# A change to a kernel

A Trainium2 kernel in raw Bass. Each change is traced through the code before it is run; then its result is given, and at the end why.

## The inputs

From the reference program:

~~~python
D_MODEL = 1024
BATCH = 1
SEQ = 512
DEPTH = 2
GRID_W = 64
CTX_LEN = 256
N_MIXERS = 3
N_MOD = 9
D_FF = 2816
EPS = 1e-6
N_FOURIER_GROUPS = 4
D_CONV = D_MODEL
CONV_K = 31
N_HEADS = 16
HEAD_DIM = D_MODEL // N_HEADS
WIN_R = 8
WIN_C = 16
Q_BLOCK_C = 16
K_BAND_C = 32
N_COL_BLOCKS = GRID_W // Q_BLOCK_C
NEG_INF = -1e30
N_LAYERS_A = len(range(0, DEPTH, N_MIXERS))
N_LAYERS_B = len(range(1, DEPTH, N_MIXERS))
N_LAYERS_C = len(range(2, DEPTH, N_MIXERS))
kernel_name = "hybrid_fnet_conformer_natten_prefix_dit"
_drawn_inputs = setup_inputs
def setup_inputs(seed: int = 0) -> dict:
    key = jax.random.key(seed)
    ks = jax.random.split(key, 24)
    D = D_MODEL
    def nrm(k, shape, s):
        return jax.random.normal(k, shape, jnp.float32) * s
    return {
        "x": nrm(ks[0], (BATCH, SEQ, D), 1.0),
        "c": nrm(ks[1], (BATCH, D), 1.0),
        "ctx": nrm(ks[2], (BATCH, CTX_LEN, D), 1.0),
        "c_ctx": nrm(ks[3], (D,), 1.0),
        "w_mod": nrm(ks[4], (DEPTH, D, N_MOD * D), 0.5 * D ** -0.5),
        "b_mod": nrm(ks[5], (DEPTH, N_MOD * D), 0.02),
        "w_ff_in": nrm(ks[6], (DEPTH, 2, D, 2 * D_FF), D ** -0.5),
        "w_ff_out": nrm(ks[7], (DEPTH, 2, D_FF, D), D_FF ** -0.5),
        "fnet_w_out": nrm(ks[8], (N_LAYERS_A, D, D), D ** -0.5),
        "fnet_b_out": nrm(ks[9], (N_LAYERS_A, D), 0.02),
        "conv_w_in": nrm(ks[10], (N_LAYERS_B, D, 2 * D_CONV), D ** -0.5),
        "conv_b_in": nrm(ks[11], (N_LAYERS_B, 2 * D_CONV), 0.02),
        "conv_w_dw": nrm(ks[12], (N_LAYERS_B, CONV_K, D_CONV), CONV_K ** -0.5),
        "conv_b_dw": nrm(ks[13], (N_LAYERS_B, D_CONV), 0.02),
        "conv_ln_g": 1.0 + nrm(ks[14], (N_LAYERS_B, D_CONV), 0.02),
        "conv_ln_b": nrm(ks[15], (N_LAYERS_B, D_CONV), 0.02),
        "conv_w_out": nrm(ks[16], (N_LAYERS_B, D_CONV, D), D_CONV ** -0.5),
        "conv_b_out": nrm(ks[17], (N_LAYERS_B, D), 0.02),
        "na_w_qkv": nrm(ks[18], (N_LAYERS_C, D, 3 * D), D ** -0.5),
        "na_q_gain": 1.0 + nrm(ks[19], (N_LAYERS_C, HEAD_DIM), 0.02),
        "na_k_gain": 1.0 + nrm(ks[20], (N_LAYERS_C, HEAD_DIM), 0.02),
        "na_rpb": nrm(ks[21], (N_LAYERS_C, N_HEADS, 2 * WIN_R - 1, 2 * WIN_C - 1), 0.1),
        "na_w_o": nrm(ks[22], (N_LAYERS_C, D, D), D ** -0.5),
    }
def setup_inputs(seed=0):
    import zlib
    import numpy as np
    out = dict(_drawn_inputs(seed))
    spreads = {}
    factors = {'fnet_b_out': 8.0,
     'conv_b_in': 8.0,
     'conv_b_dw': 8.0,
     'conv_ln_g': 8.0,
     'conv_ln_b': 8.0,
     'conv_b_out': 8.0}
    for name, (base, spread) in spreads.items():
        noise = np.random.default_rng([zlib.crc32(name.encode()), seed]).standard_normal(out[name].shape)
        drawn = base * np.exp(spread * noise) if base else spread * noise
        out[name] = __import__('jax').numpy.asarray(drawn.astype(out[name].dtype))
    for name, factor in factors.items():
        out[name] = (out[name] * factor).astype(out[name].dtype)
    return out
~~~

## The kernel

This version passes the check below. Parts that the changes do not touch are left out, as marked.

~~~python
from contextlib import ExitStack
import numpy as np
import concourse.bass as bass
from concourse import mybir
F32 = mybir.dt.float32
F32R = mybir.dt.float32r
ALU = mybir.AluOpType
ACT = mybir.ActivationFunctionType
P = 128
EPS = 1e-6
N_GROUPS = 4
def hybrid_backbone(nc, x, c, w_mod, b_mod, w_ff_in, w_ff_out, fnet_w_out, fnet_b_out, conv_w_in,
                    conv_b_in, conv_w_dw, conv_b_dw, conv_ln_g, conv_ln_b, conv_w_out, conv_b_out,
                    dft_pair, dft_tail, out):
    T = x.shape[1]
    D = x.shape[2]
    KD = D // P
    TC = T // P
    FF = w_ff_out.shape[2]
    NI = FF // (2 * P)
    TAPS = conv_w_dw.shape[1]
    HALO = TAPS // 2
    NV = 9
    MU = 512
    UC = MU // P
    NMU = NV * D // MU
    GW = D // N_GROUPS
    assert T == 512 and D == 1024 and FF == NI * 2 * P and NI % 2 == 1 and GW == 2 * P
    HEAD = 4
    ROWS = 2 * NMU
    HEAD_ROW = ROWS - HEAD
    FF_UNIT0 = [HEAD, HEAD + NI + 1, HEAD + 2 * (NI + 1), None]
    UNIT_STEPS = [NI - 1, NI - 1, 2 * NMU - FF_UNIT0[2] - 2]
    LOOP_STEPS = [4, 4, 2, 4]
    assert NI == 11 and UNIT_STEPS[2] == 6
# ... lines 36 to 39 left out
    POOL_TAPS = [list(range(e, e + p)) for e, p in SPLIT]
    DVE_TAPS = [list(range(e + p, TAPS)) for e, p in SPLIT]
    assert sum(e - NE for e, _ in SPLIT) <= 13
    def before(ch, taps, less=0):
# ... lines 44 to 46 left out
    FF_PHASE = [FFA, FFB, FFC, FFD]
# ... lines 48 to 55 left out
    for ph, f in ((FFA, 0), (FNET, None), (FFB, 1), (FFC, 2), (CONV, None), (FFD, 3)):
        nxt = ph + 1
        if f is not None:
# ... lines 59 to 74 left out
    PAIR = {FFA: 0, FNET: NI, FFB: NI + 3, FFC: 2 * NI + 3, CONV: 3 * NI + 3, FFD: 3 * NI + 9}
    TAIL = {FFA: 0, FNET: NI, FFB: NI + 1, FFC: 2 * NI + 1, FFD: 3 * NI + 1}
    HB = {"x": 0, FFA: KD}
# ... lines 78 to 84 left out
    NORM_PROJ = {2: FNET, 6: CONV}
    HALF_ADDS = KD - 2
    HT = T // 2
    HALF = [slice(0, HT), slice(HT, T)]
    def last_round_h(f):
        return HB[FF_PHASE[f]] + KD * (NI - 1)
    def h_ready(n, hf, o):
        if n in NORM_FF:
            return last_round_h(NORM_FF[n]) + KD * hf + o + 1
        first = HB[NORM_PROJ[n]]
        return first + o + 1 if o < KD - 2 else first + KD - 2 + 2 * hf + (o - KD + 2) + 1
    MOD_CALLS = [(0, 2, 0), (2, 4, HEAD), (4, NI + 3, HEAD + 2), (NI + 3, NI + 5, NI + 5),
                 (NI + 5, 2 * NI + 4, NI + 7), (2 * NI + 4, 2 * NMU - 2, 2 * NI + 6)]
    MOD_T_BANK = [0, 6, 0, 6, 0, 0]
    GATE_MOD = [3, 5, 6, 7]
# ... lines 100 to 102 left out
    OUT_ORDER = [(2 * hf + t, half) for hf in range(2) for half in range(2) for t in range(2)]
    OUT_BY_ACT = [0, 1, 2, 3, 5, 7]
    ctx = ExitStack()
    with ctx:
        def sb(name, shape, dt=F32):
            return ctx.enter_context(nc.sbuf_tensor(name, shape, dt))
        def sem(name):
            return ctx.enter_context(nc.semaphore(name))
        h = sb("h", [P, KD, T])
        a_hi = sb("a_hi", [P, KD, T], F32R)
        a_lo = sb("a_lo", [P, KD, T], F32R)
        p_hi = sb("p_hi", [P, 2, 2, T], F32R)
        p_lo = sb("p_lo", [P, 2, 2, T], F32R)
# ... lines 116 to 119 left out
        raw_mod = sb("raw_mod", [P, 2, 4, MU])
        mod_acc = sb("mod_acc", [P, MU])
        mod_acc_hi = sb("mod_acc_hi", [P, MU], F32R)
        mod_acc_lo = sb("mod_acc_lo", [P, MU], F32R)
        tmp_a = sb("tmp_a", [P, 2, T])
        tmp_b = sb("tmp_b", [P, 2, T])
        tmp_c = sb("tmp_c", [P, 2, T])
        sq_sum = sb("sq_sum", [P, T])
        u_pad = sb("u_pad", [P, 3, T + 2 * HALO])
# ... lines 129 to 139 left out
        silu_c = sb("silu_c", [P, KD])
# ... lines 141 to 146 left out
        vec_rows = tmp_c[0:64, 1, 0:P]
        bmod_rows = tmp_c[0:NV * KD, 0, 0:2 * P].rearrange("k (l p) -> k l p", l=2)
        wdw_rows = raw_down[0:TAPS, 0:KD]
        y_conv = raw_mod[:].rearrange("p a b n -> p (a b) n")
        y_hi = p_hi[:].rearrange("p a b n -> p (a b) n")
        y_lo = p_lo[:].rearrange("p a b n -> p (a b) n")
        extra_taps = [tmp_b[:].rearrange("p a n -> p (a n)")[:, m * P:(m + 1) * P] for m in range(8)]
        extra_taps += [mod_acc[:, m * P:(m + 1) * P] for m in range(4)] + [tap_last[:]]
        pool_acc = tmp_c
        pool_term = raw_down[:].rearrange("p a n -> p (a n)").rearrange("p (s n) -> p s n", s=TERMS)
        diag = tmp_b[:, 0].rearrange("p (t n) -> p t n", t=TC)
        x_rows = raw_mod[:].rearrange("p a b n -> p (a b n)").rearrange("p (t d) -> p t d", t=TC)
        out_rows = [raw_pair[s][:].rearrange("p a b n -> p (a b n)").rearrange("p (t d) -> p t d", t=TC)
                    for s in range(2)]
        slot_rows = [raw_pair[s][:].rearrange("p a b n -> p (a b n)").rearrange("p (k n) -> p k n", k=KD)
                     for s in range(2)]
        head_rows = [slot_rows[1], slot_rows[1], slot_rows[0], raw_mod[:].rearrange("p a b n -> p (a b) n")]
        C_COL, B_IN, B_DW, LN_G, LN_B, B_OUT, B_FNET = 0, 8, 24, 32, 40, 48, 56
        ps = [ctx.enter_context(nc.psum_tensor(f"bank{b}", [P, 512], F32)) for b in range(8)]
        TOK_BANK, RSTD_BANK, MEAN_BANK, MOD_BANK, Y_SUM_BANK = 4, 5, 6, 7, 7
        HEAD_BANK = {2: 2, 3: 3}
        HALF_BANK = {1: (3, 5), 2: (4, 5), 3: (3, 5), 4: (3, 5), 6: (4, 5)}
        def tok_bank(n, hf):
            return ps[HALF_BANK[n][hf]][:, 0:2]
        def half_tmp(k):
# ... lines 172 to 177 stand in the diff
        s_x_in = sem("x_loaded")
        s_head_in = [sem(f"head_half_loaded{n}") for n in range(2 * HEAD)]
        s_pair_in = [sem(f"pair_loaded{s}") for s in range(2)]
        s_down_in = sem("down_loaded")
        s_mod_in = [sem(f"mod_half_loaded{n}") for n in range(2)]
        s_out = sem("out_stored")
        s_const = sem("constants_ready")
        s_c_t = sem("c_transposed")
        s_vec_t = sem("vec_transposed")
        s_vec = sem("vec_ready")
        s_silu_c = sem("silu_c_ready")
        s_take = sem("chunk_for_h_ready")
        s_h = sem("h_chunk_updated")
# ... lines 191 to 196 stand in the diff
        s_mod_split = sem("mod_split_ready")
        s_mod_sum = sem("mod_summed")
        s_mod_row = sem("mod_rows_updated")
        s_mod_t = sem("mod_transposed")
        s_mod = sem("mod_ready")
        s_gate = sem("gate_ready")
        s_gu = sem("gate_up_ready")
        s_silu = sem("silu_ready")
        s_prod = sem("product_ready")
        s_p_hi = sem("p_hi_ready")
        s_p = sem("p_ready")
        s_center = sem("centered_ready")
        s_sq = sem("square_ready")
        s_sq_sum = sem("squares_added")
        s_tok = sem("token_sums")
        s_std = sem("token_std")
        s_rstd = sem("token_rstd")
        s_diag = sem("diag_ready")
        s_rb = sem("rstd_broadcast")
        s_t = sem("normed_ready")
        s_a_hi = sem("a_hi_ready")
        s_a_full = sem("a_full_ready")
        s_a = sem("a_ready")
        s_half_sq = [sem(f"half_square_ready{hf}") for hf in range(2)]
        s_half_add = [sem(f"half_squares_added{hf}") for hf in range(2)]
# ... lines 222 to 263 left out
        def _(sp):
# ... lines 265 to 283 left out
            def mod_unit(layer, col):
                v = w_mod[layer].rearrange("(k p) n -> p k n", p=P)
                return [v[:, 4 * half:4 * half + 4, bass.ds(col, MU)] for half in range(2)]
            def mod_loads(unit, layer, col):
                for half, src in enumerate(mod_unit(layer, col)):
                    sp.wait_ge(s_mod_mac, unit * 8 - 24 + 4 * (half + 1))
                    sp.dma_start(raw_mod[:, half], src).then_inc(s_mod_in[half], 16)
            for t in range(TC):
                sp.dma_start(x_rows[:, t], x[0, t * P:(t + 1) * P, :]).then_inc(s_x_in, 16)
            def head_load(unit):
                for half, src in enumerate(mod_unit(0, unit * MU)):
                    sp.dma_start(head_rows[unit][:, 4 * half:4 * half + 4], src).then_inc(
                        s_head_in[2 * unit + half], 16)
# ... lines 297 to 300 left out
            sp.wait_ge(s_mod_mac, KD)
# ... lines 302 to 305 left out
            for half, src in enumerate(mod_unit(0, HEAD * MU)):
                sp.dma_start(raw_mod[:, half], src).then_inc(s_mod_in[half], 16)
            sp.wait_ge(s_mod_mac, 2 * KD)
# ... lines 309 to 311 left out
            def ff_step(f, i, unit, layer, col, load_up):
                if load_up is not None:
# ... lines 314 to 322 left out
                if unit is not None:
                    mod_loads(unit, layer, col)
            def feed_forward(f, next_pairs):
                first = PAIR[FF_PHASE[f]]
                u0 = FF_UNIT0[f]
                if u0 is not None:
                    layer, j0 = layer_unit(u0 + 1)
                    ff_step(f, 0, u0 + 1, layer, j0 * MU, lambda: ff_pair(f, 2, first + 2))
                    layer, j0 = layer_unit(u0 + 2)
                    mod_loads(u0 + 2, layer, j0 * MU)
                    layer, j0 = layer_unit(u0 + 3)
                else:
                    ff_step(f, 0, None, 0, 0, lambda: ff_pair(f, 2, first + 2))
                def step(i, odd, with_unit):
                    load_up = lambda: ff_pair(f, i + 2, first + 3 + odd)
                    if with_unit:
                        ff_step(f, i, i + (u0 + 2), layer, i * MU + (j0 - 1) * MU, load_up)
                    else:
                        ff_step(f, i, None, 0, 0, load_up)
                with sp.Fori(0, LOOP_STEPS[f]) as r:
                    for odd in range(2):
                        step(r * 2 + (1 + odd), odd, f < 3)
                for i in range(1 + 2 * LOOP_STEPS[f], NI - 2):
                    step(i, (i - 1) % 2, i < UNIT_STEPS[f])
                for n, i in enumerate((NI - 2, NI - 1)):
                    load_up = next_pairs[n] if next_pairs else None
                    if f < 2:
                        unit = u0 + 2 + i
# ... lines 351 to 381 left out
            for n, (t, half) in enumerate(OUT_ORDER):
                sp.wait_ge(s_out_row, n + 1)
                sp.dma_start(out[0, t * P:(t + 1) * P, half * 512:(half + 1) * 512],
                             out_rows[0][:, t, half * 512:(half + 1) * 512]).then_inc(s_out, 16)
            sp.wait_ge(s_out, 16 * 2 * TC)
        @block.gpsimd
        def _(pool):
            pool.memset(ident[:], 0.0).then_inc(s_const, 1)
            pool.memset(ones[:], 1.0).then_inc(s_const, 1)
            pool.memset(mean_w[:], 1.0 / D).then_inc(s_const, 1)
            pool.memset(eps_col[:], EPS).then_inc(s_const, 1)
            pool.memset(u_pad[:], 0.0).then_inc(s_const, 1)
            pool.memset(ones_r[:].bitcast(F32), 1.0).then_inc(s_const, 1)
            pool.memset(mod_rows[:], 0.0).then_inc(s_const, 1)
            pool.wait_ge(s_const, 7)
            pool.affine_select(out=ident[:], in_=ident[:], compare_op=ALU.not_equal, fill=1.0, base=0,
                               pattern=[[-1, P]], channel_multiplier=1).then_inc(s_const, 1)
            def square_add(n, hf, o):
                hs, r = HALF[hf], HN.index(n)
                pool.wait_ge(s_half_sq[hf], KD * r + o + 1)
                if o == 1:
                    pool.tensor_tensor(sq_sum[:, hs], tmp_a[:, 0, hs], tmp_a[:, 1, hs],
                                       ALU.add).then_inc(s_half_add[hf], 1)
                else:
                    pool.wait_ge(s_half_add[hf], HALF_ADDS * r + o - 1)
                    pool.tensor_tensor(sq_sum[:, hs], sq_sum[:, hs], tmp_a[:, o % 2, hs],
                                       ALU.add).then_inc(s_half_add[hf], 1)
            def ff_square_adds(n):
                for hf in range(2):
                    for o in range(1, KD - 1):
                        square_add(n, hf, o)
            def project_square_adds(n):
                for o in range(1, KD - 2):
                    for hf in range(2):
# ... lines 416 to 424 stand in the diff
                acc = pool_acc[:, ch % 2]
                for j in range(len(POOL_TAPS[ch]) - 1):
                    term = before(ch, POOL_TAPS) + j + 1
                    pool.wait_ge(s_term, term + 1)
                    if j == 0:
                        if ch >= 2:
                            pool.wait_ge(s_tap, before(ch - 2, DVE_TAPS) + 2)
                        pool.tensor_tensor(acc, pool_term[:, (term - 1) % TERMS], pool_term[:, term % TERMS],
                                           ALU.add).then_inc(s_pool_tap, 1)
                    else:
                        pool.wait_ge(s_pool_tap, adds)
                        pool.tensor_tensor(acc, acc, pool_term[:, term % TERMS], ALU.add).then_inc(s_pool_tap, 1)
                    adds += 1
            project_square_adds(6)
        @block.scalar
        def _(act):
            def pair_hi(unit, pair, j):
                b = unit[0]
                act.wait_ge(s_pair_in[pair % 2], 32 * (pair // 2 + 1))
                act.activation(w_hi[b][:], raw_pair[pair % 2][:, :, j, :], ACT.Copy).then_inc(s_w_hi[b], 1)
            def down_hi(b, loads):
                act.wait_ge(s_down_in, loads)
                act.activation(w_hi[b][:], raw_down[:], ACT.Copy).then_inc(s_w_hi[b], 1)
            def mod_hi(unit, sum_before=False):
                act.wait_ge(s_mod_mac, unit * 8 + 8)
                if sum_before:
                    act.wait_ge(s_mod_sum, unit)
                act.activation(mod_acc_hi[:], mod_acc[:], ACT.Copy).then_inc(s_mod_hi, 1)
# ... lines 453 to 498 left out
            def ff_norm(n, layer, v, next_hi_unit, among=None):
# ... lines 500 to 512 left out
                if among is None:
# ... lines 514 to 550 left out
            def gated(f, i, ch, par):
                silu(f, i, ch)
                product_hi(f, i, ch, par)
# ... lines 554 to 556 left out
            def product_hi(f, i, ch, par):
                act.wait_ge(s_prod, i * 2 + (2 * NI * f + ch + 1))
                act.activation(p_hi[:, par, ch], tmp_b[:, ch], ACT.Copy).then_inc(s_p_hi, 1)
            def next_hi(f, i, ch, par):
                pair = PAIR[FF_PHASE[f]] + par + 1
                act.wait_ge(s_pair_in[pair % 2], (i - par) * 16 + 32 * (pair // 2 + 1))
                b = UP[f][ch][0]
                act.activation(w_hi[b][:], raw_pair[pair % 2][:, :, ch, :], ACT.Copy).then_inc(s_w_hi[b], 1)
            def ff_step(f, i, par, unit, last_step, next_unit):
# ... lines 566 to 569 left out
                if unit is not None and sum_first:
                    mod_hi(unit, sum_before=True)
                gated(f, i, 0, par)
                if last_step:
                    down_hi(DOWN_LAST[f][0], 16 * (TAIL[FF_PHASE[f]] + NI))
                else:
                    next_hi(f, i, 0, par)
                if unit is not None and not sum_first:
                    mod_hi(unit)
                gated(f, i, 1, par)
                if not last_step:
                    next_hi(f, i, 1, par)
                elif next_unit is not None:
                    pair_hi(next_unit[0], next_unit[1], 0)
            def feed_forward(f, next_unit):
                u0 = FF_UNIT0[f]
# ... lines 586 to 588 left out
                if u0 is not None:
                    mod_hi(u0 - 2)
# ... lines 591 to 593 left out
                if u0 is not None:
                    mod_hi(u0 - 1, sum_before=True)
                def step(i, par, with_unit):
                    ff_step(f, i, par, i + (u0 - 1) if with_unit else None, isinstance(i, int) and i == NI - 1,
                            next_unit)
                step(1, 1, f < 3)
                with act.Fori(0, LOOP_STEPS[f]) as r:
                    for odd in range(2):
                        step(r * 2 + (2 + odd), odd, f < 3)
                for i in range(2 + 2 * LOOP_STEPS[f], NI):
                    step(i, i % 2, f < 3 and i <= UNIT_STEPS[f])
# ... lines 605 to 612 left out
            act.activation(silu_c[:], ps[MOD_BANK][:, C_COL:C_COL + KD], ACT.Silu).then_inc(s_silu_c, 1)
# ... lines 614 to 616 left out
            act.wait_ge(s_mod, 2)
# ... lines 618 to 661 left out
            for ch in range(KD):
# ... lines 663 to 669 left out
                for j, tap in enumerate(POOL_TAPS[ch]):
                    term = before(ch, POOL_TAPS) + j
                    if term >= TERMS:
                        old = term - TERMS
                        c0 = max(k for k in range(ch + 1) if before(k, POOL_TAPS) <= old)
                        act.wait_ge(s_pool_tap, before(c0, POOL_TAPS, 1) + max(old - before(c0, POOL_TAPS), 1))
                    act.activation(pool_term[:, term % TERMS], u_pad[:, ch % 3, tap:tap + T], ACT.Identity,
# ... lines 677 to 694 left out
            for n, (t, half) in enumerate(OUT_ORDER):
                if n in OUT_BY_ACT:
# ... lines 697 to 699 left out
                    act.activation(out_rows[0][:, t, half * 512:(half + 1) * 512],
                                   ps[n % 4][:], ACT.Copy).then_inc(s_out_row, 1)
        @block.vector
        def _(dve):
            def pair_lo(unit, pair, j):
                b, use = unit
                dve.wait_ge(s_w_hi[b], use + 1)
                dve.tensor_tensor(w_lo[b][:], raw_pair[pair % 2][:, :, j, :], w_hi[b][:].bitcast(F32),
                                  ALU.subtract).then_inc(s_w[b], 1)
            def down_lo(unit):
                b, use = unit
                dve.wait_ge(s_w_hi[b], use + 1)
                dve.tensor_tensor(w_lo[b][:], raw_down[:], w_hi[b][:].bitcast(F32),
                                  ALU.subtract).then_inc(s_w[b], 1)
            def mod_mac(unit, half_ready, rows):
                for k in range(KD):
                    if k % 4 == 0:
                        half_ready(k // 4)
                    if k == 0:
                        if isinstance(unit, int) and unit > 0:
                            dve.wait_ge(s_mod_split, unit)
                        dve.tensor_scalar(mod_acc[:], rows(k), silu_c[:, 0:1], None,
                                          ALU.mult).then_inc(s_mod_mac, 1)
                    else:
                        dve.wait_ge(s_mod_mac, unit * 8 + k)
                        dve.scalar_tensor_tensor(out=mod_acc[:], in0=rows(k), scalar=silu_c[:, k:k + 1],
                                                 in1=mod_acc[:], op0=ALU.mult,
                                                 op1=ALU.add).then_inc(s_mod_mac, 1)
            def mod_lo(unit):
# ... lines 729 to 740 stand in the diff
                    dve.wait_ge(s_mod_row, unit)
                dve.scalar_tensor_tensor(out=mod_rows[:], in0=ps[MOD_BANK][0:ROWS, :],
                                         scalar=ident[0:ROWS, bass.ds(unit, 1)], in1=mod_rows[:],
                                         op0=ALU.mult, op1=ALU.add).then_inc(s_mod_row, 1)
            def mod_columns(call):
                dve.wait_ge(s_mod_t, call + 1)
                row_range_columns(call, *MOD_CALLS[call])
                if call == 0:
                    row_range_columns(call, ROWS - 2, ROWS, 2)
            def row_range_columns(call, row0, row1, unit0):
                n = row1 - row0
                cols = [v[:].rearrange("p l n -> p (l n)")[:, unit0 * UC:(unit0 + n) * UC].rearrange(
# ... lines 753 to 760 stand in the diff
                q = n // 5
                dve.wait_ge(s_sq, KD * q + o + 1)
                if o == 1:
                    dve.tensor_tensor(sq_sum[:], tmp_a[:, 0], tmp_a[:, 1], ALU.add).then_inc(s_sq_sum, 1)
                else:
                    dve.wait_ge(s_sq_sum, ADDS * q + o - 1)
                    dve.tensor_tensor(sq_sum[:], sq_sum[:], tmp_a[:, o % 2], ALU.add).then_inc(s_sq_sum, 1)
            def token_rstd(n):
                q = n // 5
                dve.wait_ge(s_std, q + 1)
                dve.reciprocal(tok_rstd[:], tok_std[:]).then_inc(s_rstd, 1)
                dve.wait_ge(s_rstd, q + 1)
                for t in range(TC):
                    dve.tensor_scalar(diag[:, t], ident[:], tok_rstd[:, t:t + 1], None,
                                      ALU.mult).then_inc(s_diag, 1)
            def normed(n, src, after=()):
                q = n // 5
                def lo(k):
                    dve.wait_ge(s_a_full, KD * q + k + 1)
                    dve.tensor_tensor(a_lo[:, k], tmp_c[:, k % 2], a_hi[:, k].bitcast(F32),
                                      ALU.subtract).then_inc(s_a, 1)
                    for at, work in after:
                        if at == k:
                            work()
                dve.wait_ge(s_rb, q + 1)
                for k in range(KD):
                    if k >= 2:
                        dve.wait_ge(s_a_full, KD * q + k - 1)
                    dve.tensor_tensor(tmp_b[:, k % 2], src[:, k], ps[RSTD_BANK][:], ALU.mult).then_inc(s_t, 1)
# ... lines 790 to 792 left out
            def half_rstd(n, hf):
# ... lines 794 to 798 left out
                for t in range(2 * hf, 2 * hf + 2):
                    dve.tensor_scalar(diag[:, t], ident[:], tok_rstd[:, t:t + 1], None,
                                      ALU.mult).then_inc(s_half_diag[hf], 1)
            def half_normed(n, hf, k, layer, v):
                hs, r = HALF[hf], HN.index(n)
                if k == 0:
                    dve.wait_ge(s_half_rb[hf], r + 1)
                    dve.wait_ge(s_mod, NORM_MOD[r])
# ... lines 807 to 811 left out
                dve.scalar_tensor_tensor(out=half_tmp(k)[:, hs], in0=h[:, k, hs],
                                         scalar=mod[:, layer, (v + 1) * KD + k:(v + 1) * KD + k + 1],
                                         in1=sq_sum[:, hs] if copied else rstd_bank(n, hf), op0=ALU.mult, op1=ALU.mult).then_inc(s_half_t[hf], 1)
            def half_lo(n, hf, k, layer, v):
                hs = HALF[hf]
                dve.wait_ge(s_half_hi[hf], KD * HN.index(n) + k + 1)
                dve.scalar_tensor_tensor(out=a_lo[:, k, hs], in0=half_tmp(k)[:, hs],
                                         scalar=mod[:, layer, v * KD + k:v * KD + k + 1],
                                         in1=a_hi[:, k, hs].bitcast(F32), op0=ALU.add,
                                         op1=ALU.subtract).then_inc(s_half_a[hf], 1)
# ... lines 822 to 827 left out
            def ff_norm(n, layer, v, call, next_lo_unit, among=None):
# ... lines 829 to 844 left out
                if among is None:
# ... lines 846 to 859 left out
                among()
                half_chunks(n, 0, range(6, 8), layer, v)
                half_chunks(n, 1, range(6, 8), layer, v)
            def gated(f, i, ch, par):
                gate_product(f, i, ch)
                product_lo(f, i, ch, par)
            def gate_product(f, i, ch):
                dve.wait_ge(s_silu, i * 2 + (2 * NI * f + ch + 1))
                dve.tensor_tensor(tmp_b[:, ch], tmp_a[:, ch], ps[2 * ch + 1][:], ALU.mult).then_inc(s_prod, 1)
            def product_lo(f, i, ch, par):
                dve.wait_ge(s_p_hi, i * 2 + (2 * NI * f + ch + 1))
                dve.tensor_tensor(p_lo[:, par, ch], tmp_b[:, ch], p_hi[:, par, ch].bitcast(F32),
                                  ALU.subtract).then_inc(s_p, 1)
            def flush(f, done, d):
                dve.wait_ge(s_take, done * KD + (HB[FF_PHASE[f]] + d + 1))
                dve.scalar_tensor_tensor(out=h[:, d], in0=ps[4 + d % 4][:], scalar=half_gate[:, f, d:d + 1],
                                         in1=h[:, d], op0=ALU.mult, op1=ALU.add).then_inc(s_h, 1)
            def flush_half(f, hf, d):
                hs = HALF[hf]
                dve.wait_ge(s_take, last_round_h(f) + KD * hf + d + 1)
                dve.scalar_tensor_tensor(out=h[:, d, hs], in0=ps[4 + d % 4][:, hs], scalar=half_gate[:, f, d:d + 1],
                                         in1=h[:, d, hs], op0=ALU.mult, op1=ALU.add).then_inc(s_h, 1)
            def next_lo(f, i, ch, par):
                b, use = UP[f][ch]
                pair_lo((b, i + (use + 1)), PAIR[FF_PHASE[f]] + par + 1, ch)
            def ff_step(f, i, par, unit, last_step, next_unit, after_down):
# ... lines 886 to 902 stand in the diff
                for d in range(KD):
                    flush(f, i - 1, d)
                if not last_step:
                    next_lo(f, i, 1, par)
                elif next_unit is not None:
# ... lines 908 to 927 stand in the diff
                    if f < 2:
                        mod_columns(1 + 2 * f)
                    la, v = f // 2, 2 if f % 2 == 0 else 8
                    dve.wait_ge(s_mod, GATE_MOD[f])
                    dve.tensor_scalar(half_gate[:, f], mod[:, la, v * KD:(v + 1) * KD], 0.5, None,
                                      ALU.mult).then_inc(s_gate, 1)
                    dve.wait_ge(s_gate, f + 1)
                def step(i, par, with_unit, after_down=None):
                    ff_step(f, i, par, i + (u0 - 1) if with_unit else None, isinstance(i, int) and i == NI - 1,
                            next_unit, after_down)
                step(1, 1, f < 3, gate_columns)
                with dve.Fori(0, LOOP_STEPS[f]) as r:
                    for odd in range(2):
                        step(r * 2 + (2 + odd), odd, f < 3)
                for i in range(2 + 2 * LOOP_STEPS[f], NI):
                    step(i, i % 2, f < 3 and i <= UNIT_STEPS[f])
            def project(n, layer, v, after, first_lo_unit):
                ph = NORM_PROJ[n]
                def update(e):
                    o, hf = PROJ[e]
                    d, hs = WO_ORDER[o], slice(0, T) if hf is None else HALF[hf]
                    dve.wait_ge(s_take, HB[ph] + e + 1)
                    dve.scalar_tensor_tensor(out=h[:, d, hs], in0=ps[o % 4][:, hs],
                                             scalar=mod[:, layer, 5 * KD + d:5 * KD + d + 1], in1=h[:, d, hs],
                                             op0=ALU.mult, op1=ALU.add).then_inc(s_h, 1)
                for o in range(KD - 2):
# ... lines 954 to 973 left out
            def add_mixer_bias(layer, col):
                dve.wait_ge(s_mod, (4, 7)[layer])
                dve.tensor_tensor(mix_bias[:, layer], mod[:, layer, 5 * KD:6 * KD], vecs[:, col:col + KD],
                                  ALU.mult).then_inc(s_bias, 1)
                dve.wait_ge(s_bias, (KD + 1) * layer + 1)
                for d in range(KD):
                    dve.tensor_scalar(h[:, d], h[:, d], mix_bias[:, layer, d:d + 1], None,
                                      ALU.add).then_inc(s_bias, 1)
# ... lines 982 to 988 left out
            def head_mac(unit):
                def ready(half):
                    dve.wait_ge(s_head_in[2 * unit + half], 16)
                mod_mac(unit, ready, lambda k: head_rows[unit][:, k])
            def head_row(unit):
# ... lines 994 to 998 left out
                dve.scalar_tensor_tensor(out=mod_rows[:], in0=ps[HEAD_BANK[unit]][0:ROWS, :],
                                         scalar=ident[0:ROWS, HEAD_ROW + unit:HEAD_ROW + unit + 1],
                                         in1=mod_rows[:], op0=ALU.mult, op1=ALU.add).then_inc(s_head_row, 1)
# ... lines 1002 to 1004 left out
            mod_lo(0)
# ... lines 1006 to 1009 left out
            mod_lo(1)
# ... lines 1011 to 1018 left out
            for v in range(NV):
                dve.tensor_scalar(bmv[:, :, v], bm[:, :, v], 1.0 if v % 3 == 1 else 0.0, None,
                                  ALU.add).then_inc(s_vec, 1)
# ... lines 1022 to 1028 left out
            def spectrum_lo(g):
                for t in range(TC):
                    dve.wait_ge(s_y_hi, TC * g + t + 1)
                    dve.tensor_tensor(y_lo[:, t], ps[t][:], y_hi[:, t].bitcast(F32), ALU.subtract).then_inc(s_y, 1)
# ... lines 1033 to 1035 left out
            for g in range(N_GROUPS):
                if g + 1 < N_GROUPS:
                    spectrum_lo(g + 1)
                for cc in range(2):
                    dve.wait_ge(s_f_hi, 2 * g + cc + 1)
                    dve.tensor_tensor(a_lo[:, 2 * g + cc], ps[SEQ_BANKS[g][cc]][:], a_hi[:, 2 * g + cc].bitcast(F32),
                                      ALU.subtract).then_inc(s_f, 1)
# ... lines 1043 to 1055 left out
            for ch in range(KD + 1):
                if ch < KD:
# ... lines 1058 to 1060 left out
                    dve.scalar_tensor_tensor(out=u_pad[:, ch % 3, HALO:HALO + T], in0=ps[2 * (ch % 2)][:],
                                             scalar=vecs[:, B_IN + ch:B_IN + ch + 1], in1=tmp_a[:, ch % 2],
                                             op0=ALU.add, op1=ALU.mult).then_inc(s_u, 1)
# ... lines 1064 to 1073 left out
                for j, tap in enumerate(DVE_TAPS[c1]):
                    src, w = u_pad[:, c1 % 3, tap:tap + T], wdw[:, c1, tap:tap + 1]
                    if j == 0 and apart:
                        dve.tensor_scalar(even, src, w, None, ALU.mult).then_inc(s_tap, 1)
# ... lines 1078 to 1088 left out
                    dve.scalar_tensor_tensor(out=dst, in0=src, scalar=w, in1=acc, op0=ALU.mult,
                                             op1=ALU.add).then_inc(s_tap, 1)
                dve.wait_ge(s_tap, taps + n_taps)
                if apart:
                    dve.tensor_tensor(y_conv[:, c1], y_conv[:, c1], even, ALU.add).then_inc(s_merge, 1)
                    dve.wait_ge(s_merge, c1 + 1)
                    dve.wait_ge(s_pe_tap, c1 + 1)
                dve.tensor_tensor(y_conv[:, c1], y_conv[:, c1], bank, ALU.add).then_inc(s_merge, 1)
                if c1 >= 1:
# ... lines 1098 to 1100 left out
                    dve.tensor_tensor(sq_sum[:] if apart else ps[Y_SUM_BANK][:],
                                      y_conv[:, 0] if c1 == 1 else ps[Y_SUM_BANK][:], y_conv[:, c1],
                                      ALU.add).then_inc(s_y_sum, 1)
# ... lines 1104 to 1106 left out
            for d in range(KD):
                dve.tensor_tensor(y_conv[:, d], y_conv[:, d], ps[MEAN_BANK][:],
                                  ALU.subtract).then_inc(s_center, 1)
# ... lines 1110 to 1122 left out
            for n, (t, half) in enumerate(OUT_ORDER):
                if n not in OUT_BY_ACT:
                    dve.wait_ge(s_out_t, n + 1)
                    dve.wait_ge(s_out_row, n)
                    dve.tensor_copy(out_rows[0][:, t, half * 512:(half + 1) * 512],
                                    ps[n % 4][:]).then_inc(s_out_row, 1)
        @block.tensor
        def _(pe):
# ... lines 1131 to 1134 left out
            def mod_sum(unit):
                pe.wait_ge(s_mod_split, unit + 1)
                pe.matmul(ps[MOD_BANK][0:ROWS, :], ones_r[:], mod_acc_hi[:], start=True, stop=False,
                          skip_group_check=True)
                pe.matmul(ps[MOD_BANK][0:ROWS, :], ones_r[:], mod_acc_lo[:], start=False, stop=True,
                          skip_group_check=True).then_inc(s_mod_sum, 1)
# ... lines 1141 to 1147 left out
            def head_sum(unit):
                for half in range(2):
                    pe.wait_ge(s_head_in[2 * unit + half], 16)
                    for k in range(4 * half, 4 * half + 4):
                        ins = pe.matmul(ps[HEAD_BANK[unit]][0:ROWS, :], silu_c[:, k:k + 1].to_broadcast([P, ROWS]),
# ... lines 1153 to 1205 left out
            def first_two(units, n, done):
                for hf in range(2):
                    for ch, (b, use) in enumerate(units):
                        if hf == 0:
                            pe.wait_ge(s_w[b], use + 1)
                        ins = in_half(b, 2 * ch, n, hf, ch == 0)
                        if hf == 1:
                            ins.then_inc(done, 1)
            def in_chunk(b, banks, waits_a, done):
                for k in range(KD):
                    if waits_a:
                        pe.wait_ge(s_a_hi, k + 1)
                    for s in range(2):
                        tile_hi, tile_lo = w_hi[b][:, s * KD + k], w_lo[b][:, s * KD + k]
                        pe.matmul(ps[banks + s][:], tile_hi, a_hi[:, k], start=k == 0, stop=False,
                                  skip_group_check=True)
                        pe.matmul(ps[banks + s][:], tile_lo, a_hi[:, k], start=False, stop=False,
                                  skip_group_check=True)
                    if waits_a:
                        pe.wait_ge(s_a, k + 1)
                    for s in range(2):
                        ins = pe.matmul(ps[banks + s][:], w_hi[b][:, s * KD + k], a_lo[:, k], start=False,
                                        stop=k == KD - 1, skip_group_check=True)
                ins.then_inc(done, 1)
            def up(f, i, ch, waits_a):
                b, use = UP[f][ch]
                pe.wait_ge(s_w[b], i + (use + 1))
# ... lines 1233 to 1239 stand in the diff
                for d in range(KD):
                    if d >= 4:
# ... lines 1242 to 1247 stand in the diff
                        ins = product(ps[4 + d % 4][:], w_hi[b][:, j * KD + d], w_lo[b][:, j * KD + d],
                                      p_hi[:, par, j], p_lo[:, par, j], j == 0, j == 1)
                    ins.then_inc(s_take, 1)
            def feed_forward(f, n):
                u0 = FF_UNIT0[f]
                if f == 0:
                    up(f, 0, 0, True)
                    up(f, 0, 1, False)
                else:
                    first_two(UP[f], n, s_gu)
                if u0 is not None:
                    pe.wait_ge(s_mod_row, u0 - 2)
                    mod_sum(u0 - 2)
                def step(i, par, with_unit, late_unit=False):
                    up(f, i, 0, False)
                    if late_unit:
                        pe.wait_ge(s_mod_row, u0 - 1)
                        mod_sum(u0 - 1)
                        if f < 2:
                            mod_transpose(1 + 2 * f)
                    up(f, i, 1, False)
                    unit = None
                    if with_unit:
                        unit = i + (u0 - 1)
                        if late_unit:
                            pe.wait_ge(s_mod_row, u0)
# ... lines 1274 to 1280 stand in the diff
                        step(r * 2 + (2 + odd), odd, f < 3)
                for i in range(2 + 2 * LOOP_STEPS[f], NI):
                    step(i, i % 2, f < 3 and i <= UNIT_STEPS[f])
                b, use = DOWN_LAST[f]
                pe.wait_ge(s_w[b], use + 1)
                pe.wait_ge(s_p, 2 * NI * (f + 1))
            def last_down(f, hf, ds):
                hs, b = HALF[hf], DOWN_LAST[f][0]
                for d in ds:
                    pe.wait_ge(s_h, last_round_h(f) + KD * hf + d - 3)
                    for j in range(2):
                        ins = product(ps[4 + d % 4][:, hs], w_hi[b][:, j * KD + d], w_lo[b][:, j * KD + d],
                                      p_hi[:, 0, j, hs], p_lo[:, 0, j, hs], j == 0, j == 1)
                    ins.then_inc(s_take, 1)
            def last_round(f, n):
                last_down(f, 0, range(4))
                mod_transpose(2 if f == 0 else 3 + f)
                last_down(f, 0, range(4, KD))
                last_down(f, 1, range(4))
                half_sums(n, 0)
                last_down(f, 1, range(4, 6))
                half_spread(n, 0)
                last_down(f, 1, range(6, KD))
            def project(uses, order_waits, n):
                first = HB[NORM_PROJ[n]]
                for e, (o, hf) in enumerate(PROJ):
                    b, use = uses[o // 2]
                    hs, dd = slice(0, T) if hf is None else HALF[hf], o % 2
                    if dd == 0 and hf != 1:
                        pe.wait_ge(s_w[b], use + 1)
                    if o >= 4:
                        pe.wait_ge(s_h, first + (o - 3 if hf != 1 else e - 1))
# ... lines 1313 to 1401 left out
            def conv_taps(ch):
# ... lines 1403 to 1406 left out
                for j, tap in enumerate(PE_TAPS[ch]):
                    pe.wait_ge(s_diag_tap, before(ch, PE_TAPS) + j + 1)
                    ins = pe.matmul(ps[4 + ch % 2][:], tap_matrix(ch, j), u_pad[:, ch % 3, tap:tap + T],
# ... lines 1410 to 1428 left out
            def out_transpose(n):
                t, half = OUT_ORDER[n]
                pe.wait_ge(s_h, last_round_h(3) + KD * (n // 4) + 4 * half + 4)
                if n >= 4:
                    pe.wait_ge(s_out_row, n - 3)
                for j in range(4):
                    ins = pe.transpose(ps[n % 4][:, j * P:(j + 1) * P], h[:, 4 * half + j, t * P:(t + 1) * P], ident[:])
# ... lines 1436 to 1443 left out
def dft_tables(T, D):
# ... lines 1445 to 1448 left out
    ks = np.arange(T)
    ang = 2 * np.pi * ((ks[:, None] * ks[None, :]) % T) / T
    seq = np.concatenate([np.cos(ang), -np.sin(ang)], axis=1) / np.sqrt(T)
    unit0 = np.zeros((P, 16, P))
    unit0[:, :8] = chan.reshape(2, P, 4, P).transpose(1, 0, 2, 3).reshape(P, 8, P)
    rows = seq.reshape(T // P, P, 2 * T).transpose(1, 0, 2)
# ... lines 1455 to 1478 left out
~~~

## The check

Each version is built for the chip and then run in the instruction-level simulator with its race detector on. The run must end, and the outputs must be finite and agree with the reference within bounds. A version can fail by a data race, a semaphore race, a deadlock, NaN or inf, wrong values, a read of memory that it has not written, or a refusal by the build. The simulator fills memory that was never written with NaN and refuses most reads of bytes that still belong to an earlier tile.

## Change 1, to the kernel above

~~~diff
--- before.py
+++ after.py
@@ -172,6 +172,7 @@
             return (tmp_b if k % 4 < 2 else tmp_c)[:, k % 2]
         def rstd_bank(n, hf):
             return ps[HALF_BANK[n][hf]][:, HT:T]
+        mod_term = u_pad[:, 0:2, HALO:HALO + T]
         SEQ_BANKS = [(4, 6)] * (N_GROUPS - 1) + [(1, 2)]
         s_c_in = sem("c_loaded")
         s_vec_in = sem("vec_loaded")
@@ -191,6 +192,7 @@
         s_w_hi = [sem(f"w_hi_ready{b}") for b in range(3)]
         s_w = [sem(f"w_ready{b}") for b in range(3)]
         s_mod_mac = sem("mod_accumulated")
+        s_mod_term = sem("mod_term_ready")
         s_head_sum = sem("head_summed")
         s_head_row = sem("head_rows_updated")
         s_mod_hi = sem("mod_hi_ready")
@@ -416,9 +418,40 @@
                         square_add(n, hf, o)
                 for hf in range(2):
                     square_add(n, hf, KD - 2)
+            def mod_unit(unit):
+                loads = unit * 16 + 16 * (3 - HEAD)
+                def term(j):
+                    if j % 4 == 0:
+                        pool.wait_ge(s_mod_in[j // 4], loads)
+                    if j >= 3:
+                        pool.wait_ge(s_mod_mac, unit * 8 + j - 1)
+                    pool.tensor_scalar(mod_term[:, j % 2], raw_mod[:, j // 4, j % 4], silu_c[:, j:j + 1], None,
+                                       ALU.mult).then_inc(s_mod_term, 1)
+                pool.wait_ge(s_mod_in[0], loads)
+                pool.wait_ge(s_mod_split, unit)
+                pool.tensor_scalar(mod_acc[:], raw_mod[:, 0, 0], silu_c[:, 0:1], None,
+                                   ALU.mult).then_inc(s_mod_mac, 1)
+                term(1)
+                for j in range(1, KD):
+                    if j + 1 < KD:
+                        term(j + 1)
+                    pool.wait_ge(s_mod_term, unit * 7 + j - 14)
+                    pool.wait_ge(s_mod_mac, unit * 8 + j)
+                    pool.tensor_tensor(mod_acc[:], mod_acc[:], mod_term[:, j % 2], ALU.add).then_inc(s_mod_mac, 1)
+                pool.wait_ge(s_mod_hi, unit + 1)
+                pool.wait_ge(s_mod_sum, unit)
+                pool.tensor_tensor(mod_acc_lo[:], mod_acc[:], mod_acc_hi[:].bitcast(F32),
+                                   ALU.subtract).then_inc(s_mod_split, 1)
+            def ff_units(f):
+                first = FF_UNIT0[f] - 2
+                for unit in range(first, first + UNIT_STEPS[f] + 2):
+                    mod_unit(unit)
+            ff_units(0)
             ff_square_adds(1)
             project_square_adds(2)
+            ff_units(1)
             ff_square_adds(3)
+            ff_units(2)
             ff_square_adds(4)
             adds = 0
             for ch in range(KD):
@@ -729,12 +762,6 @@
                 dve.wait_ge(s_mod_hi, unit + 1)
                 dve.tensor_tensor(mod_acc_lo[:], mod_acc[:], mod_acc_hi[:].bitcast(F32),
                                   ALU.subtract).then_inc(s_mod_split, 1)
-            def mod_half_ready(loads):
-                def ready(half):
-                    dve.wait_ge(s_mod_in[half], loads)
-                return ready
-            def ring_rows(k):
-                return raw_mod[:, k // 4, k % 4]
             def mod_row(unit):
                 dve.wait_ge(s_mod_sum, unit + 1)
                 if not isinstance(unit, int) or unit > 0:
@@ -753,8 +780,6 @@
                     "p (u c) -> p c u", c=UC) for v in (mod, bmod)]
                 src = ps[MOD_T_BANK[call]][:, 0:UC * ROWS].rearrange("p (c u) -> p c u", c=UC)[:, :, row0:row1]
                 dve.tensor_tensor(cols[0], src, cols[1], ALU.add).then_inc(s_mod, 1)
-            def ring_mac(unit):
-                mod_mac(unit - 2, mod_half_ready(16 * (unit - HEAD + 1)), ring_rows)
             def square_add(n, o):
                 if o == 0:
                     return
@@ -886,17 +911,11 @@
                 down_lo((DOWN[f][0], i + (DOWN[f][1] - 1)))
                 if after_down is not None:
                     after_down()
-                if unit is not None:
-                    mod_mac(unit, mod_half_ready(i * 16 + 16 * (FF_UNIT0[f] - HEAD + 2)), ring_rows)
-                if unit is not None and after_down is not None:
-                    mod_lo(unit)
                 gated(f, i, 0, par)
                 if last_step:
                     down_lo(DOWN_LAST[f])
                 else:
                     next_lo(f, i, 0, par)
-                if unit is not None and after_down is None:
-                    mod_lo(unit)
                 gated(f, i, 1, par)
                 if unit is not None:
                     mod_row(unit)
@@ -908,20 +927,13 @@
                     pair_lo(next_unit[0], next_unit[1], 0)
             def feed_forward(f, next_unit):
                 u0 = FF_UNIT0[f]
-                if u0 is not None:
-                    ring_mac(u0)
                 gate_product(f, 0, 0)
                 next_lo(f, 0, 0, 0)
-                if u0 is not None:
-                    mod_lo(u0 - 2)
                 product_lo(f, 0, 0, 0)
-                if u0 is not None:
-                    mod_mac(u0 - 1, mod_half_ready(16 * (u0 + 2 - HEAD)), ring_rows)
                 gated(f, 0, 1, 0)
                 next_lo(f, 0, 1, 0)
                 if u0 is not None:
                     mod_row(u0 - 2)
-                    mod_lo(u0 - 1)
                 def gate_columns():
                     if u0 is not None:
                         mod_row(u0 - 1)
@@ -1233,7 +1245,7 @@
                 if not (isinstance(i, int) and i == 0):
                     pe.wait_ge(s_prod, i * 2 + (2 * NI * f + ch - 1))
                 in_chunk(b, 2 * ch, waits_a, s_gu)
-            def down(f, done, par, unit):
+            def down(f, done, par, unit, columns=None):
                 b = DOWN[f][0]
                 pe.wait_ge(s_w[b], done + (DOWN[f][1] + 1))
                 pe.wait_ge(s_p, done * 2 + (2 * NI * f + 2))
@@ -1242,6 +1254,8 @@
                         pe.wait_ge(s_h, done * KD + (HB[FF_PHASE[f]] + d - 3))
                     else:
                         pe.wait_ge(s_h, done * KD + (HB[FF_PHASE[f]] + d - 3))
+                    if d == 2 and columns is not None:
+                        pe.wait_ge(s_mod, columns)
                     if d == 3 and unit is not None:
                         pe.wait_ge(s_mod_row, unit + 1)
                     for j in range(2):
@@ -1274,7 +1288,7 @@
                         else:
                             pe.wait_ge(s_h, i * KD + (HB[FF_PHASE[f]] - KD))
                         mod_sum(unit)
-                    down(f, i - 1, 1 - par, unit)
+                    down(f, i - 1, 1 - par, unit, GATE_MOD[f] if late_unit and f < 2 else None)
                 step(1, 1, f < 3, late_unit=f < 3)
                 with pe.Fori(0, LOOP_STEPS[f]) as r:
                     for odd in range(2):
~~~

### Trace

1. The diff, hunk by hunk.
 - `mod_term`: a new view of `u_pad` rows 0 and 1, centre columns 15..526, fp32.
 - `s_mod_term`: a new semaphore.
 - Pool: `mod_unit` and `ff_units(0..2)` are added around the square adds. They touch `raw_mod`, `silu_c`, `mod_term`, `mod_acc`, `mod_acc_hi`, `mod_acc_lo`, `s_mod_in`, `s_mod_term`, `s_mod_mac`, `s_mod_split`, `s_mod_hi`, `s_mod_sum`.
 - DVE: `mod_half_ready`, `ring_rows` and `ring_mac` go; in `ff_step` and `feed_forward` the ring `mod_mac` and `mod_lo` calls go. `mod_row` stays.
 - PE: `down` gains `columns`, a wait on `s_mod` at d == 2, used at step 1 for f < 2.

2. Unit ranges. NMU = 18, FF_UNIT0 = 4, 16, 28, UNIT_STEPS = 10, 10, 6. `range(first, first + UNIT_STEPS[f] + 2)` gives 2..13, 14..25, 26..33. The old DVE calls gave u0-2, u0-1, then i+u0-1 for i = 1..UNIT_STEPS: the same 32 units. Units 0 and 1 remain on DVE through `head_mac`.

3. Load counts. `loads = unit * 16 + 16 * (3 - HEAD)` is 16(unit-1). Unit 2 waits for 16, unit 14 for 208, unit 33 for 512. The old step form, `i * 16 + 16 * (FF_UNIT0[f] - HEAD + 2)` at f = 0, i = 1, is 48; unit 4 now gives 48. Equal.

4. Can SP refill `raw_mod` too early? SP waits `unit * 8 - 24 + 4 * (half + 1)`. Load 5, half 0, waits for 20. On Pool, 20 is the completion of unit 2's add j = 3, which waited for term 3, the last reader of half 0. Half 1 waits for 24, add j = 7, past term 7. The next load cannot increment `s_mod_in[half]` before Pool has passed its own wait, so no wait is met by a later load.

5. Pool's inner chain, unit 2. The first op waits for `s_mod_split` >= 2 and takes `s_mod_mac` to 17. Term 1 fills slot 1, term 2 slot 0. Add 1 waits for `s_mod_term` >= 14+1-14 = 1 and mac >= 17, giving 18. Term 3 overwrites slot 1 and waits for mac >= 16+2 = 18, exactly add 1. Middle: term 5 waits for 20, add 3. Last: add 7 waits for term 7 and mac 23, and gives 24. Unit 33's add 7 waits for 231+7-14 = 224 terms, 32 units times 7.
 Terms run one ahead of adds; could term 2's increment satisfy the wait for term 1? The Trainium skill's page on the TensorE clock gate calls GpSimd's queue strict FIFO per core, and its GPSIMD page completes an instruction only when all cores are done. Each core finishes its share of term 1 before that of term 2, so counts arrive in order.
 At a unit's start, terms 1 and 2 overwrite slots last read by adds 7 and 6 of the previous unit. `pool.wait_ge(s_mod_split, unit)` comes after `mod_hi`, which waited for mac 8·unit. Closed.

6. Handover from DVE. Both engines increment `s_mod_mac` and `s_mod_split`. Pool's first increment of either follows `s_mod_split` >= 2, the result of DVE's `mod_lo(1)`, so DVE's 16 macs and two splits are all earlier. `silu_c` was read by those DVE macs, so Pool inherits its readiness.

7. `mod_term` bytes. Pool's `memset(u_pad[:], 0.0)` is followed by `pool.wait_ge(s_const, 7)`. The padding columns are outside the view. Conv writes `u_pad` on DVE; before that DVE runs `mod_row(33)`, waiting for `s_mod_sum` 34, which needs split 34, which is after Pool's last add. No write of conv can overtake the view's use. The printed aliases do not take `u_pad`. `y_conv` over `raw_mod` and `extra_taps` over `mod_acc` close by the same chain.

8. `mod_acc_hi`: formerly, except at u0-1, the DVE macs followed `mod_row(unit-1)`, so ACT inherited the end of PE's previous sum. Pool's macs do not wait for that sum. Can `mod_hi(unit)` overwrite `mod_acc_hi` while PE reads it for unit-1?
 - First unit, f = 0: ACT has waited `s_mod` >= 2, whose columns come after the transposed rows and so after sum 1.
 - First unit, f = 1 and 2: sums 13 and 25 precede the last down round on PE; ACT then works through a norm fed by later PE matmuls.
 - u0-1: `sum_before=True` waits explicitly.
 - Step 1: the definition of `sum_first` is left out. In the old code DVE ran `mod_lo(u0)` before `gated(f, 1, 0)`, while ACT's late `mod_hi` follows `product_hi`; a false `sum_first` there would have deadlocked, so it is true and the wait on `s_mod_sum` holds.
 - Middle, i = 5, f = 0, unit 8: ACT's `mod_hi(8)` follows `silu(f, 5, 0)`, which needs `up(0, 5, 0)`. PE issued sum 7 in step 4, before that. The Trainium skill's TensorE page says matmuls complete in program order. Ordered.
 - Last, i = 10, unit 13: the same.

9. `mod_acc_lo` and `mod_acc`. Pool's split waits for `s_mod_hi` unit+1 and `s_mod_sum` unit, covering both the high part it reads and PE's read of the old low part. The next first write to `mod_acc` waits for that split, after ACT's read.

10. Bank 6. `mod_transpose(1 + 2 * f)` writes bank 6 and DVE's `mod_columns` reads it; `down` at d = 2 writes `ps[6]`. The order used to come through the split of u0, after `gate_columns`. Now `pe.wait_ge(s_mod, columns)` carries it. Call 0 increments twice, so call 1 brings 3 and call 3 brings 5; GATE_MOD gives 3 and 5. For f = 2 there is no transpose at step 1 and no wait is needed. DVE reaches `mod_columns` in `after_down`, needing only sum u0-1 and the transpose, both earlier on PE: no cycle.

11. Bank 7. Does `mod_sum` still follow DVE's reads now that Pool splits? In a middle step PE waits for `s_h` i·KD + HB - KD, past the old d = 7 flush, and the earlier `down` waited for `s_mod_row` at d == 3. At step 1 the waits are `s_mod_row` u0-1 and u0. For the first sum of f = 1 and 2, PE has finished `first_two` over both halves, whose inputs DVE produced after its last half flush of bank 7. The half waits inside `in_half` are left out, but its operands are DVE's `a_lo`. Closed as far as printed.

12. Could the schedule lock? Step 1: ACT's `mod_hi(u0)` needs sum u0-1, which needs `up(f, 1, 0)` (weights from step 0) and `mod_row(u0-2)` in DVE's prelude. Middle: PE's sum needs Pool's split, which needs ACT's hi after channel 0; DVE's channel 0 no longer waits on anything of the unit. Pool reaches `ff_square_adds(1)` after unit 13, whose hi is in FFA's last step, before norm 1's squares. `project_square_adds(2)` precedes unit 14, needed only in FFB. Units 26..33 precede norm 4. No cycle.

13. Legality. Every Pool operand is in SBUF, as the Trainium skill requires (GpSimd cannot touch PSUM). The scalar is a [P, 1] fp32 operand. The new output is `mod_acc_lo` in F32R from a Pool subtract; the Trainium skill does not say whether that engine may write it, and no printed line refuses it. Mult then add keeps fp32 arithmetic. The removed names have no printed caller left.

14. Weighing: no fault was found. The riskiest access is ACT's overwrite of `mod_acc_hi`, closed by `silu`'s dependence on `up(f, i, 0)` and by `sum_before` at the edges; next is bank 6, closed by the new `s_mod` wait. Remaining doubt is in left-out lines and the F32R output on Pool. The forecast is a pass.

Verdict before the run: it passes the check (chance of passing: 77 in 100).

### Result

The version passed the check. It also gave the right result on a Trainium2 chip.

## Why change 1 passed

A near version failed with a data race:

~~~text
PsumBankConflict: PSUM bank conflict (core 0): PE WRITE(bank6) and the earlier DVE READ(bank6) both use PSUM bank 6, partitions 0-31, and nothing orders them: the earlier instruction is DVE instruction #83 and engine PE is only synchronized with DVE instructions through #82.
Prior Instruction I-3036 : DVE TensorTensor wait:S[mod_transposed]>=2 out=[dt.float32@mod_set+16:[[144, 128], [1, 4], [4, 2]]] in=[dt.float32@bank6_set+2:[[512, 128], [36, 4], [1, 2]], dt.float32@bmod_set+16:[[144, 128], [1, 4], [4, 2]]] op=AluOpType.add  update:S[mod_ready]++1
[cut]
~~~

From that version to this one:

~~~diff
--- before.py
+++ after.py
@@ -445,6 +445,6 @@
             def ff_units(f):
                 first = FF_UNIT0[f] - 2
-                with pool.Fori(0, UNIT_STEPS[f] + 2) as r:
-                    mod_unit(r + first)
+                for unit in range(first, first + UNIT_STEPS[f] + 2):
+                    mod_unit(unit)
             ff_units(0)
             ff_square_adds(1)
@@ -1246,5 +1246,5 @@
                     pe.wait_ge(s_prod, i * 2 + (2 * NI * f + ch - 1))
                 in_chunk(b, 2 * ch, waits_a, s_gu)
-            def down(f, done, par, unit):
+            def down(f, done, par, unit, columns=None):
                 b = DOWN[f][0]
                 pe.wait_ge(s_w[b], done + (DOWN[f][1] + 1))
@@ -1255,4 +1255,6 @@
                     else:
                         pe.wait_ge(s_h, done * KD + (HB[FF_PHASE[f]] + d - 3))
+                    if d == 2 and columns is not None:
+                        pe.wait_ge(s_mod, columns)
                     if d == 3 and unit is not None:
                         pe.wait_ge(s_mod_row, unit + 1)
@@ -1287,5 +1289,5 @@
                             pe.wait_ge(s_h, i * KD + (HB[FF_PHASE[f]] - KD))
                         mod_sum(unit)
-                    down(f, i - 1, 1 - par, unit)
+                    down(f, i - 1, 1 - par, unit, GATE_MOD[f] if late_unit and f < 2 else None)
                 step(1, 1, f < 3, late_unit=f < 3)
                 with pe.Fori(0, LOOP_STEPS[f]) as r:
~~~

The likeliest break is PSUM bank 6 in step 1 of a feed-forward. `mod_transpose(1 + 2 * f)` fills it, DVE's `mod_columns` reads it, and `down` writes `ps[4 + d % 4]`, which is bank 6 at d == 2. In the kernel before the change, DVE ran `mod_lo(unit)` after `after_down()`. PE's `mod_sum(u0)` waited for that split, so the read came first. Once Pool makes the split, that order is gone. PE's remaining `pe.wait_ge(s_mod_row, u0)` reaches only `mod_row(u0 - 1)`, which DVE issues just before `mod_columns`. For f = 0, done = 0, d = 2 the `s_h` wait is for 7, since `HB[FFA]` is KD = 8; that count is reached by the updates of `h` before FFA's first, so it does not order the read.

The message names the reader: `S[mod_transposed]>=2`, input at `bank6_set+2`, output at `mod_set+16`. That is call 1, `(2, 4, HEAD)`. PE is synchronized only through #82, likely `mod_row(u0 - 1)`; the writer is likely the d == 2 product.

The added `pe.wait_ge(s_mod, columns)` waits for 3 at f = 0 and 5 at f = 1, the counts after calls 1 and 3. The rule is in the message, and the Trainium skill's PSUM page says the same: two engines on one bank and quadrant need ordering. The near version also used a Pool `Fori`; the message does not concern it.

The trace in hindsight. The forecast was right. Step 10 decided it: it names the lost order through the split and closes it with the counts 3 and 5. Step 14 put `mod_acc_hi` ahead of bank 6; the near version failed at bank 6. Steps 8 and 11 rest partly on left-out lines: the norm waits, the `silu` wait and `in_half`. In step 8 `sum_first` is inferred soundly from the old order of `mod_lo` and `product_hi`. The result settles step 13's doubt over Pool writing F32R, and the left-out waits as far as the check and one right chip result reach.

To carry over. When work that increments a semaphore moves from one engine to another, list what the old engine had finished before that increment, and give each PSUM read among them that no remaining wait covers its own wait before another engine reuses the bank.
